# A change to a kernel

A Trainium2 kernel in raw Bass. Each change is traced through the code before it is run; then its result is given, and at the end why.

## The inputs

From the reference program:

~~~python
D_MODEL = 1024
BATCH = 1
SEQ = 1024
DEPTH = 2
DEC_BATCH = 8
DEC_SEQ = 1
PAST_LEN = 4096
PAGE_SIZE = 128
N_EVEN = (DEPTH + 1) // 2
N_ODD = DEPTH // 2
MIX_W = D_MODEL
A_W = MIX_W // 2
B_W = MIX_W - A_W
H_B = 8
HD_B = B_W // H_B
CONV_A_W = 3
Q_BLOCK = 128
E_IN = 3 * A_W + 3 * B_W + H_B
C_W = MIX_W // 2
H_C = 4
DK_C = C_W // H_C
CHUNK = 128
P_W = MIX_W - C_W
POOL_WINDOWS = (2, 4, 8, 16)
POOL_G = P_W // len(POOL_WINDOWS)
POOL_PREV = max(POOL_WINDOWS) - 1
O_IN = 4 * C_W + 2 * H_C + P_W
D_FF = ((8 * D_MODEL // 3 + 127) // 128) * 128
FFN_CONV_W = 3
EPS = 1e-6
kernel_name = 'hybrid_conv_fox_mlstm_pool_step'
~~~

The reference program's inputs, by name, type and shape:

~~~text
x_prompt: float32 [1, 1024, 1024]
x_sample: float32 [8, 1, 1024]
cache_k: float32 [1, 320, 128, 8, 64]
cache_v: float32 [1, 320, 128, 8, 64]
cache_logf: float32 [1, 320, 128, 8]
state_conv_a: float32 [1, 8, 2, 512]
state_mlstm_c: float32 [1, 8, 4, 128, 128]
state_mlstm_n: float32 [1, 8, 4, 128]
state_mlstm_m: float32 [1, 8, 4]
state_pool: float32 [1, 8, 15, 512]
state_ffn_conv: float32 [2, 8, 2, 2816]
page_table: int32 [8, 32]
norm_mix: float32 [2, 1024]
norm_ffn: float32 [2, 1024]
norm_final: float32 [1024]
w_in_even: float32 [1, 1024, 3080]
b_forget_even: float32 [1, 8]
conv_a: float32 [1, 3, 512]
w_out_even: float32 [1, 1024, 1024]
w_in_odd: float32 [1, 1024, 2568]
b_igate_odd: float32 [1, 4]
b_fgate_odd: float32 [1, 4]
w_pool_odd: float32 [1, 4, 128, 128]
pool_scale_odd: float32 [1, 512]
w_out_odd: float32 [1, 1024, 1024]
w_up: float32 [2, 1024, 5632]
ffn_conv_w: float32 [2, 3, 2816]
ffn_conv_b: float32 [2, 2816]
w_down: float32 [2, 2816, 1024]
~~~

## The kernel

This version passes the check below. Parts that the changes do not touch are left out, as marked.

~~~python
from contextlib import ExitStack
import numpy as np
import concourse.bass as bass
from concourse import mybir
F32 = mybir.dt.float32
F32R = mybir.dt.float32r
I32 = mybir.dt.int32
ALU = mybir.AluOpType
ACT = mybir.ActivationFunctionType
AX = mybir.AxisListType
RMAX = bass.bass_isa.ReduceOp.max
P = 128
D = 1024
ND = D // P
TP = 1024
NB = TP // P
B = 8
T = TP + B
BANKS = 3
TC = T // BANKS
PAGES = 32
PG = 4
GROUPS = B * PAGES // PG
HB, HD = 8, 64
HC, DK = 4, 128
NW = 4
# ... lines 27 to 29 left out
SLOTS = 3
# ... lines 31 to 48 left out
CVW = 2 + T + 6
# ... lines 50 to 57 left out
T_N0, T_GE, T_IE = 0, 1, 2
# ... lines 59 to 103 left out
ORDER = attention_order()
ROUNDS = []
for _k in range(HB * NB):
    ROUNDS.append((ROUNDS[-1] if ROUNDS else 0) + BLOCKS[_k % NB] // 4 + 1)
PT_ROUNDS = ROUNDS[-1]
# ... lines 109 to 119 stand in the diff
    if not isinstance(value, int) or value > 0:
        eng.wait_ge(sem, value)
class Own:
    def __init__(self, eng, sem):
        self.eng, self.sem, self.n = eng, sem, 0
# ... lines 125 to 133 left out
def trunk(nc, a, o):
    with ExitStack() as ctx:
        E = ctx.enter_context
        def sb(name, shape, dt=F32):
            return E(nc.sbuf_tensor(name, shape, dt))
        def sem(name):
            return E(nc.semaphore(name))
        XT = sb("XT", [P, ND, T])
        with nc.sbuf_tensor("HF", [P, 2, ND * T], F32) as HF:
# ... lines 143 to 149 left out
        with nc.sbuf_tensor("KT", [P, NW, T], F32) as KT:
            pass
        KLO = sb("KLO", [P, NW, T], F32R)
        with nc.sbuf_tensor("QT", [P, NW, T], F32) as QT:
            pass
        with nc.sbuf_tensor("QLO", [P, NW, T], F32R) as QLO:
# ... lines 156 to 158 left out
        SCR = sb("SCR", [P, B, PAGES, HB])
        QB = sb("QB", [P, 2, NW * P])
        with nc.sbuf_tensor("GA", [HB, T], F32) as GA:
            pass
        FHI = sb("FHI", [HB, T], F32R)
        with nc.sbuf_tensor("GB", [HB, T], F32) as GB:
# ... lines 165 to 179 left out
        MX = sb("MX", [P, B, HB])
        MXA = sb("MXA", [P, B, HB])
        RSS = MX
# ... lines 183 to 193 left out
        with nc.sbuf_tensor("PW", [P, NW, P], F32) as PW:
            pass
        KTMP = sb("KTMP", [P, 2, PAGES, HB])
        SBC = sb("SBC", [P, HC, 3, B])
        G = [E(nc.psum_tensor(f"G{s}", [P, BANKS, 512], F32)) for s in range(2)]
        M0 = E(nc.psum_tensor("M0", [P, 512], F32))
        M1 = E(nc.psum_tensor("M1", [P, 512], F32))
        XF = XT[:].rearrange("p c t -> p (c t)")
        KF = KT[:].rearrange("p c t -> p (c t)")
        VF = VTOK[:].rearrange("p c t -> p (c t)")
        GF = [g[:].rearrange("p a b -> p (a b)") for g in G]
# ... lines 205 to 213 stand in the diff
        LG = VF[:, 0:2048].rearrange("p (s q h) -> p s q h", s=2, h=HB)
        LT = VF[:, 2048:4096].rearrange("p (s h g) -> p s h g", s=2, h=HB)
        TMP = [XT[:, 4], XT[:, 5]]
        CVX = XF[:, 6 * T:6 * T + CVW]
        NEGF = [XT[:, 4, 0:TP], XT[:, 7, 0:TP]]
        SC = [XT[:, 5], XT[:, 6]]
        PTS = [WRAW[:, 0], WRAW[:, 1]]
# ... lines 221 to 228 stand in the diff
        HR = [VF[:, 0:T], VF[:, T:2 * T]]
        PX = XF[:, 0:PXW]
        PD = [XF[:, PXW:2 * PXW], XF[:, 2 * PXW:3 * PXW]]
        SX = XF[:, 3 * PXW:3 * PXW + B * 16].rearrange("p (b r) -> p b r", r=16)
        PZ = [XT[:, 6], XT[:, 7]]
        C0 = HF[:, 0, 0:HC * B * DK].rearrange("p (s e) -> p s e", e=DK)
        VB = HF[:, 1, 0:B * 512].rearrange("p (b f) -> p b f", b=B)
        AROW, MROW = GA[0:HC, 0:TP], GB[0:HC, 0:TP]
        TROW = SCR[:].rearrange("p b g h -> p (b g h)")[0:HC, 0:T]
        MAXROW = TROW[:, 0:TP]
        SPOOL = SCR[:].rearrange("p b g h -> p (b g h)")[:, 1548:1548 + NW * B * PREV].rearrange(
# ... lines 240 to 251 left out
        def by3(x):
            return x.rearrange("p (b t) -> p b t", b=BANKS)
# ... lines 254 to 256 left out
        par_in = sem("par_in")
        pages_in = sem("pages_in")
        fpar_in = sem("fpar_in")
        loaded = sem("loaded")
        qrow_sbuf = sem("qrow_sbuf")
# ... lines 262 to 277 stand in the diff
        fout_ready = sem("fout_ready")
        outs = sem("outs")
        fpb_ready = sem("fpb_ready")
# ... lines 281 to 319 left out
        ssum = sem("ssum")
        qk_new = sem("qk_new")
# ... lines 322 to 328 left out
        back_lo = sem("back_lo")
        back_lo_dve = sem("back_lo_dve")
# ... lines 331 to 361 left out
        back_hi = sem("back_hi")
# ... lines 363 to 366 left out
        sshift = sem("sshift")
        sprob = sem("sprob")
# ... lines 369 to 384 left out
        kd_mul = sem("kd_mul")
        k_mul = sem("k_mul")
        k_added = sem("k_added")
        cvx_zero = sem("cvx_zero")
        smax_ready = sem("smax_ready")
        smax_all = sem("smax_all")
# ... lines 391 to 396 left out
        def _(sp):
            sp.dma_start(XT[:, :, 0:TP], a["xp"]).then_inc(x_in, 16)
            sp.dma_start(XT[:, :, TP:T], a["xs"]).then_inc(x_in, 16)
            sp.dma_start(CON[:], a["con"]).then_inc(par_in, 16)
            sp.dma_start(PT[:], a["pt"]).then_inc(pages_in, 16)
            sp.dma_start(GWR[:], a["gw"]).then_inc(par_in, 16)
            sp.dma_start(PRM[:], a["prm"]).then_inc(par_in, 16)
            sp.dma_start(SELC[:], a["selc"]).then_inc(par_in, 16)
            sp.dma_start(FPRM[:], a["fprm"][0]).then_inc(fpar_in, 16)
            def bcast_row(t, row):
                return t[bass.ds(row, 1), :].to_broadcast([P, NW * P])
            def pages_of(g):
                return nc.values_load_multi_w_load_instructions(
                    PT[0:1, g * PG:(g + 1) * PG], engines=(mybir.EngineType.SP,), min_val=0,
                    max_val=a["ck"].shape[0] - 1,
# ... lines 412 to 449 stand in the diff
            sp.dma_start(XT[:, :, 0:TP], a["xp"]).then_inc(x_in, 16)
            sp.dma_start(XT[:, :, TP:T], a["xs"]).then_inc(x_in, 16)
            sp.wait_ge(fout_ready, NF)
# ... lines 453 to 455 left out
            sp.wait_ge(h_raw, 3 * BANKS * ND)
# ... lines 457 to 463 left out
            sp.wait_ge(tile_done, T_P[3] + 1)
            sp.dma_start(C0, a["c0"]).then_inc(c0_in, 16)
            for b in range(B):
                sp.dma_start(VB[:, b], bcast_row(o["v_scr"], b)).then_inc(vb_in, 16)
# ... lines 468 to 476 left out
            sp.wait_ge(cst_ready, HC * NB)
# ... lines 478 to 492 left out
        def _(pe):
# ... lines 494 to 499 left out
            def unit(u, t, free, lo):
                slot = u % SLOTS
                pe.wait_ge(w_lo, lo)
                wait(pe, tile_free[t % 2], free)
# ... lines 504 to 506 left out
                mm.then_inc(tile_done, 1)
            def plain_unit(u, t):
                unit(u, t, t // 2, u + 1)
            def norm(n):
                t = T_N[n]
                pe.wait_ge(sq_summed, (n + 1) * (ND - 1))
                wait(pe, tile_free[t % 2], t // 2)
                for b in range(BANKS):
                    pe.matmul(psum_tile(t)[:, b], ones, third(ACC, b), start=True, stop=True
                              ).then_inc(tile_done if b == BANKS - 1 else sq_psum, 1)
# ... lines 517 to 521 left out
            def normed_tiles(n, tiles):
# ... lines 523 to 525 left out
                for b in range(BANKS):
                    for k in range(ND):
                        pe.wait_ge((h_lo_dve, h_lo_pool)[k % 2], (n * BANKS + b) * (ND // 2) + k // 2 + 1)
                        for t, out, weights, _ in tiles:
# ... lines 530 to 533 left out
                            if b == BANKS - 1 and k == ND - 1:
                                mm.then_inc(tile_done, 1)
            def first_tiles(order, tiles):
                for t, _, _, ready in tiles:
                    pe.wait_ge(*ready)
                    pe.wait_ge(tile_free[t % 2], t // 2)
                for n, (k, waits) in enumerate(order):
                    for done, value in waits:
                        pe.wait_ge(done, value)
                    for t, out, weights, _ in tiles:
                        mm = passes(out, *weights(k), HHI[:, k], HLO[:, k], n == 0, n == ND - 1)
                        if n == ND - 1:
                            mm.then_inc(tile_done, 1)
            def values_turned(j, layer):
                t = (T_IE if layer == 0 else T_IO) + 8 + j
                pe.wait_ge(tile_free[t % 2], freed(t))
                for r in range(2):
                    n = (layer * NW + j) * 2 + r
                    wait(pe, vt_sbuf, n)
# ... lines 553 to 556 left out
            def forgets_turned(r):
# ... lines 558 to 560 left out
                wait(pe, lt_sbuf, r)
# ... lines 562 to 564 left out
            def forgets_summed(r):
# ... lines 566 to 568 left out
                wait(pe, bias_sbuf, r)
# ... lines 570 to 576 left out
            pe.wait_ge(par_in, 16 * PAR_LOADS)
            norm(0)
            normed_tiles(0, [gate_tile(0, T_GE), unit_tile(U_IE, T_IE)])
            for u in range(24):
# ... lines 581 to 586 left out
                if u == 4:
                    pe.wait_ge(lt_sbuf, 4)
                    for s in range(2):
                        pe.wait_ge(tile_free[s], freed(T_IE + 2 + s))
                    for j in range(NW):
                        mm = pe.transpose(M0[0:B, j * P:(j + 1) * P], QT[:, j, TP:T], ident)
# ... lines 593 to 595 left out
                    values_turned(u - 9, 0)
            def values(g):
                b, p0 = g // 8, (g % 8) * PG
                if g == 0:
# ... lines 600 to 609 stand in the diff
                pe.wait_ge(v_masked, b + 1)
                for c in range(NW):
                    mm = pe.matmul(M0[:, 64 + b * NW + c:65 + b * NW + c], VM[b % 2][:, c * P:(c + 1) * P],
                                   ones[:, 0:1], start=True, stop=True)
# ... lines 614 to 628 left out
            def sample_sums():
                pe.wait_ge(ssum, 1)
                pe.wait_ge(qk_new, 1)
# ... lines 632 to 638 left out
            def turns(h, qb, k):
                pe.wait_ge(p_ready, k + 1)
                for r in range(qb // 4 + 1):
                    n = rounds[0]
                    wait(pe, pt_sbuf, n - 1)
# ... lines 644 to 648 left out
            def results(h, qb, k, batch=None):
                pe.wait_ge(pt_sbuf, ROUNDS[k])
                wait(pe, o_sbuf, k)
# ... lines 652 to 662 left out
            for x, item in enumerate(ORDER):
                wait(pe, s_free[x % 2], x // 2)
# ... lines 665 to 675 left out
                else:
# ... lines 677 to 682 left out
                    pe.wait_ge(o_sbuf, (2 * j + 2) * NB)
# ... lines 684 to 689 left out
                k = item[1] * NB + item[2]
                for g in range(VALUES[k - 1] if k else 0, VALUES[k]):
                    values(g)
                if len(late) == 2:
                    results(*late.pop(0), BATCH_SUMMED.get(k))
                late.append((item[1], BLOCKS[item[2]], k))
# ... lines 696 to 703 stand in the diff
            def mlp(layer):
                tb, ub = T_F[layer], U_F[layer]
                norm(2 * layer + 1)
                def down(t, u, plus, hid):
                    pe.wait_ge(hid_lo, hid)
                    for m in range(ND):
                        tt = t + m
                        pe.wait_ge(tile_free[tt % 2], plus(tt // 2))
                        for jj in range(2):
                            slot = (u + jj) % SLOTS
                            mm = passes(psum_tile(tt), WHI[:, slot, m * P:(m + 1) * P], WLO[:, slot, m * P:(m + 1) * P],
                                        HIDH[:, jj], HIDL[:, jj], jj == 0, jj == 1)
                        mm.then_inc(tile_done, 1)
# ... lines 717 to 730 left out
            for u in range(20):
# ... lines 732 to 748 left out
                if u == 15:
                    pe.wait_ge(vrow_sbuf, 1)
                    pe.wait_ge(srows_ready, 1)
                    for h in range(HC):
                        mm = pe.matmul(M0[:, h * 3 * B:(h + 1) * 3 * B], ident[0:HC, h:h + 1].to_broadcast([HC, P]),
                                       SROWS[:].rearrange("p k b -> p (k b)")[:, 0:3 * B], start=True, stop=True)
                    mm.then_inc(srows_psum, 1)
# ... lines 756 to 762 stand in the diff
                            mm = pe.matmul(psum_tile(t)[:, c], PW[:, g], PZ[g % 2][:, c * TC:(c + 1) * TC],
                                           start=True, stop=True)
                        mm.then_inc(tile_done, 1)
            def sample_results(b):
# ... lines 767 to 771 left out
                for h in range(HC):
                    mm = pe.matmul(M0[:, 192 + h * B + b:193 + h * B + b], C0[:, b * HC + h], QT[:, h, TP + b:TP + b + 1],
# ... lines 774 to 778 left out
            def chunk_in(i):
                ch, h = divmod(i, HC)
                cols = slice(ch * P, (ch + 1) * P)
                wait(pe, xa_sbuf, i - 1)
# ... lines 783 to 787 left out
                pe.transpose(x[:, 3 * P:4 * P], KT[:, h, cols], ident).then_inc(xa_psum, 1)
            def chunk_out(i):
# ... lines 790 to 793 left out
                wait(pe, cst_ready, i - 3)
                wait(pe, hc_ready, i - 1)
                wait(pe, cst_ready, i - 1)
# ... lines 797 to 812 left out
            pe.wait_ge(hc_ready, HC * NB)
            pe.wait_ge(cst_ready, HC * NB)
# ... lines 815 to 822 left out
        def _(act):
            own = Own(act, own_act)
            A = nc.scalar.activation
            def load(u):
                if u < U_END:
                    wait(act, w_lo, u - SLOTS + 1)
# ... lines 829 to 833 left out
            def high(u):
                if u < U_END:
                    act.wait_ge(w_loaded[u % SLOTS], 16 * (u // SLOTS + 1))
                    if u >= SLOTS:
                        act.wait_ge(tile_done, last_tile(u - SLOTS) + 1)
# ... lines 839 to 843 left out
            def evacuate(out, t, func=ACT.Copy, rows=P, **kw):
                act.wait_ge(tile_done, t + 1)
# ... lines 846 to 855 left out
            def norm(n, halves=True):
# ... lines 857 to 859 left out
                for b in range(BANKS):
                    if b < BANKS - 1:
                        act.wait_ge(sq_psum, n * (BANKS - 1) + b + 1)
                    else:
                        act.wait_ge(tile_done, t + 1)
                    A(third(RSTD, b), psum_tile(t)[:, b], ACT.Sqrt, bias=PRM[:, O_EPS:O_EPS + 1], scale=1.0 / D
                      ).then_inc(tile_free[t % 2] if b == BANKS - 1 else std_ready, 1)
                if halves:
                    for b in range(BANKS):
                        for c in range(ND):
                            act.wait_ge(h_raw, (n * BANKS + b) * ND + c + 1)
# ... lines 871 to 881 left out
            act.wait_ge(par_in, 16 * PAR_LOADS)
# ... lines 883 to 891 left out
            def forgets_summed(r):
                half, hq = r // 2, r % 2
                act.wait_ge(bias_psum, r + 1)
                A(SCR[:, half * 4:half * 4 + 4, :, hq * 4:hq * 4 + 4].rearrange("p b g h -> p h (b g)"),
                  M1[:].rearrange("p (h g) -> p h g", g=P), ACT.Copy).then_inc(bias_sbuf, 1)
            norm(0)
            t = T_GE
            act.wait_ge(tile_done, t + 1)
# ... lines 900 to 908 left out
            for u in range(24):
# ... lines 910 to 912 left out
                elif u < 8:
                    evacuate(KT[:, j], t)
                    act.dma_start(o["k"][j], KT[:, j]).then_inc(act_outs, 16)
# ... lines 916 to 947 left out
            def pair_high(j):
                A(KHI[j][:, 0:TP], KT[:, j, 0:TP], ACT.Copy).then_inc(att_in_hi, 1)
                A(QHI[j][:, 0:TP], QT[:, j, 0:TP], ACT.Copy).then_inc(att_in_hi, 1)
# ... lines 951 to 958 left out
            def turned(h, qb, k):
                for r in range(qb // 4 + 1):
# ... lines 961 to 963 left out
                    wait(act, o_done, k - 1)
                    A(PTS[k % 2][:, r * 512:r * 512 + w], G[n % 2][:, 2, 0:w], ACT.Copy).then_inc(pt_sbuf, 1)
                    rounds[0] = n + 1
            def result(h, qb, k):
                act.wait_ge(rsum_ready, k + 1)
                act.wait_ge(o_done, k + 1)
                if h >= 2 and h % 2 == 0:
                    act.wait_ge(s_done, ORDER.index(("t", h // 2 - 1)) + 1)
                A(OT[:, qb, (h % 2) * HD:(h % 2 + 1) * HD], M0[:, 0:HD], ACT.Copy, scale=FMX[:, 3, k % 4:k % 4 + 1]
                  ).then_inc(o_sbuf, 1)
            def conv_back(j):
                act.wait_ge(a_saved, 16 * NW)
                act.dma_start(QT[:, j, 0:TP], o["a_scr"][j][:, 0:TP]).then_inc(back_in[j], 16)
                act.dma_start(AS[:, j], o["a_scr"][j][:, TP:T]).then_inc(back_in[j], 16)
            def conv_high(j):
                act.wait_ge(back_in[j], 32)
                A(HHI[:, j, 0:TP], QT[:, j, 0:TP], ACT.Copy).then_inc(back_hi, 1)
            late = []
# ... lines 982 to 988 stand in the diff
                    act.wait_ge(s_done, x + 1)
                    A(NEGF[h % 2], GF[x % 2][:, 0:TP], ACT.Copy).then_inc(s_free[x % 2], 1)
                    return
                if item[0] == "s":
                    k = item[1] * NB + item[2]
                    n = (BLOCKS[item[2]] + 1) * P
                    act.wait_ge(sc_ready, k + 1)
                    wait(act, rsum_ready, k - 3)
                    A(SC[k % 2][:, 0:n], SC[k % 2][:, 0:n], ACT.Exp, bias=FMX[:, 1, k % 4:k % 4 + 1],
                      accum_out=FMX[:, 2, k % 4:k % 4 + 1]).then_inc(p_ready, 1)
                    if late:
                        turned(*late[-1])
                    if len(late) == 2:
                        result(*late.pop(0))
                    late.append((item[1], BLOCKS[item[2]], k))
                    return
                j = item[1]
                if x == len(ORDER) - 1:
                    turned(*late[1])
                    conv_back(j)
# ... lines 1009 to 1015 stand in the diff
                act.wait_ge(s_done, x + 1)
# ... lines 1017 to 1037 stand in the diff
            load(U_OE + 3)
            load(U_OE + 4)
            def project(u, t, n):
                for m in range(ND):
                    act.wait_ge(tile_done, t + m + 1)
# ... lines 1043 to 1046 left out
            def mlp(layer):
                tb, ub = T_F[layer], U_F[layer]
                norm(2 * layer + 1)
                def gate(jj, t, done, free, conv):
                    act.wait_ge(tile_done, done)
                    wait(act, conv_done, conv)
                    wait(act, fout_ready, conv)
# ... lines 1054 to 1061 left out
                for jj in range(2):
# ... lines 1063 to 1066 left out
                    act.wait_ge(tile_done, t + 2)
# ... lines 1068 to 1071 left out
                def step(i):
                    def used_at(u, done):
                        if isinstance(i, int):
                            act.wait_ge(tile_done, done)
# ... lines 1076 to 1078 left out
                        act.wait_ge(tile_done, done)
# ... lines 1080 to 1101 left out
                act.wait_ge(tile_done, tb + 12 * FI)
# ... lines 1103 to 1107 left out
            act.wait_ge(tile_done, t + 1)
# ... lines 1109 to 1111 left out
            for u in range(20):
# ... lines 1113 to 1142 left out
                if u == 4:
                    act.wait_ge(acol_psum, 1)
                    A(ACOL[:].rearrange("p c h -> p (c h)"), M0[:, 0:NB * HC], ACT.Copy).then_inc(acol_ready, 1)
# ... lines 1146 to 1148 left out
                if u == 5:
                    act.wait_ge(sgate_args, 1)
                    A(SROWS[:, 0:3].rearrange("p k b -> p (k b)"), SROWS[:, 4:7].rearrange("p k b -> p (k b)"),
                      ACT.Exp).then_inc(srows_ready, 1)
# ... lines 1153 to 1164 left out
            def chunk_in(i):
# ... lines 1166 to 1168 left out
                wait(act, kw_ready, i - 1)
                wait(act, hc_ready, i - 3)
# ... lines 1171 to 1176 left out
                A(w[:, 0:P], w[:, 0:P], ACT.Exp, bias=ACOL[:, ch, h:h + 1]).then_inc(w_exp, 1)
# ... lines 1178 to 1182 left out
            for i in range(HC * NB):
                if i >= 1:
                    wait(act, apv_ready, i - HC + 1)
# ... lines 1186 to 1188 left out
                if i in (8, 10, 12, 14):
                    c = i // 2 - 4
                    act.wait_ge(pool_back, 16)
                    A(HHI[:, NW + c], HF[:, 1, (NW + c) * T:(NW + c + 1) * T], ACT.Copy).then_inc(back_hi, 1)
            chunk_out(HC * NB - 1)
            act.wait_ge(hc_ready, HC * NB)
# ... lines 1195 to 1208 left out
        def _(dve):
# ... lines 1210 to 1213 left out
            def add_square(n, c):
# ... lines 1215 to 1217 left out
                TT(ACC, ACC, SQ[c % 2], ALU.add).then_inc(sq_summed, 1)
            def norm(n):
# ... lines 1220 to 1222 left out
                if n == 0:
                    dve.wait_ge(par_in, 16 * PAR_LOADS)
                def inverse(b):
                    if b < BANKS - 1:
                        dve.wait_ge(std_ready, n * (BANKS - 1) + b + 1)
# ... lines 1228 to 1230 left out
                def low(b, c):
                    dve.wait_ge(h_hi, (n * BANKS + b) * ND + c + 1)
# ... lines 1233 to 1236 left out
                if n == 4:
                    for b in range(BANKS):
                        inverse(b)
                    for c in range(ND):
                        STT(out=XT[:, c], in0=XT[:, c], scalar=gain(c), in1=RSTD, op0=ALU.mult, op1=ALU.mult
                            ).then_inc(y_ready, 1)
                    return
                for b in range(BANKS):
                    inverse(b)
                    for c in range(ND):
                        if c >= 4:
                            dve.wait_ge((h_lo_dve, h_lo_pool)[c % 2], (n * BANKS + b) * (ND // 2) + (c - 4) // 2 + 1)
                        STT(out=third(HN[c % 4], b), in0=third(XT[:, c], b), scalar=gain(c), in1=third(RSTD, b),
                            op0=ALU.mult, op1=ALU.mult).then_inc(h_raw, 1)
# ... lines 1251 to 1257 stand in the diff
                    if g % 8 == 0:
                        dve.wait_ge(qb_loaded, 16 * (b + 1))
# ... lines 1260 to 1278 stand in the diff
                nc.vector.tensor_reduce(KTMP[:, (g // 8) % 2, at:at + 2].rearrange("p g h -> p (g h)"),
                                        pages.rearrange("p g (h d) -> p (g h) d", d=HD),
                                        AX.X, ALU.add).then_inc(summed, 1)
            norm(0)
            dve.wait_ge(logf_in, 32)
            nc.vector.tensor_reduce(TOT[:], LG.rearrange("p s q h -> p s h q"), AX.X, ALU.add).then_inc(tot_ready, 1)
            dve.wait_ge(logsig_in, 1)
            STT(out=GA[:], in0=GA[:], scalar=0.0, in1=GB[:], op0=ALU.min, op1=ALU.subtract).then_inc(logf_ready, 1)
            dve.wait_ge(logf_ready, 1)
            nc.vector.tensor_tensor_scan(GB[:, 0:TP], ones[0:HB, 0:1].to_broadcast([HB, TP]), GA[:, 0:TP], 0.0,
                                         ALU.mult, ALU.subtract).then_inc(fcum_ready, 1)
# ... lines 1290 to 1299 left out
            for u in range(24):
# ... lines 1301 to 1304 left out
                if u >= 12 and kind == 1:
# ... lines 1306 to 1312 left out
                    dve.wait_ge(tile_done, t + 1)
# ... lines 1314 to 1322 left out
                if u >= 12 and kind == 2:
                    dve.wait_ge(tile_done, t + 1)
# ... lines 1325 to 1330 left out
            def inverse(k):
                dve.wait_ge(p_ready, k + 1)
                wait(dve, o_sbuf, k - 3)
                nc.vector.reciprocal(FMX[:, 3, k % 4:k % 4 + 1], FMX[:, 2, k % 4:k % 4 + 1]).then_inc(rsum_ready, 1)
            def attend(x):
                h, step = ORDER[x][1:]
                k, n = h * NB + step, (BLOCKS[step] + 1) * P
                if step == 0:
                    xn = ORDER.index(("n", h))
                    dve.wait_ge(s_free[xn % 2], xn // 2 + 1)
                if k >= 2:
                    dve.wait_ge(pt_psum, ROUNDS[k - 2])
                dve.wait_ge(s_done, x + 1)
                nc.vector.tensor_tensor_reduce(SC[k % 2][:, 0:n], GF[x % 2][:, 0:n], NEGF[h % 2][:, 0:n], 1.0,
                                               -3.0e38, ALU.add, ALU.max, FMX[:, 0, k % 4:k % 4 + 1]
                                               ).then_inc(s_free[x % 2], 1)
                dve.wait_ge(s_free[x % 2], x // 2 + 1)
                TS(FMX[:, 1, k % 4:k % 4 + 1], FMX[:, 0, k % 4:k % 4 + 1], -1.0, None, ALU.mult).then_inc(sc_ready, 1)
                if k:
                    inverse(k - 1)
                return h, step, k
            dve.wait_ge(act_outs, 16 * (NW + 1))
            dve.wait_ge(att_in_hi, 1)
            TT(FLO[:, 0:TP], GB[:, 0:TP], FHI[:, 0:TP].bitcast(F32), ALU.subtract).then_inc(att_in_lo, 1)
# ... lines 1355 to 1374 stand in the diff
                dve.wait_ge(fin_psum, 1)
                dve.wait_ge(v_summed, B)
                for par in range(2):
                    r = slice(64 * par, 64 * par + 64)
                    by_b = lambda v: v.rearrange("p b (c two) -> p c b two", two=2)[:, :, :, par]
                    own.link(nc.vector.tensor_copy(c4(2)[r], by_b(MXA[r])))
                    own.link(nc.vector.tensor_copy(c4(3)[r], by_b(M1[r, 64:128].rearrange("p (b h) -> p b h", b=B))))
                dve.wait_ge(o_sbuf, HB * NB)
                own.link(nc.vector.tensor_copy(c4(8), M0[:, 64:64 + NW * B].rearrange("p (b c) -> p c b", b=B)))
                own.link(nc.vector.tensor_copy(SM[:, 9], M1[:, 160:192]))
                own.link(TT(SM[:, 1], M1[:, 128:160], SM[:, 9], ALU.subtract))
                own.link(TT(SM[:, 9], SM[:, 1], SM[:, 2], ALU.max))
                own.link(TT(SM[:, 4], SM[:, 2], SM[:, 9], ALU.subtract))
                TT(SM[:, 5], SM[:, 1], SM[:, 9], ALU.subtract).then_inc(fin_args, 1)
            def sample_attention():
# ... lines 1390 to 1396 left out
                TT(SM[:, 10], SM[:, 8], SM[:, 9], ALU.mult).then_inc(fin_att, 1)
                dve.wait_ge(fin_att, 1)
                dve.wait_ge(fin_hi, 1)
                TT(HLO[:, NW:ND, TP:T], c4(10), HHI[:, NW:ND, TP:T].bitcast(F32), ALU.subtract).then_inc(sfeat, 1)
            def masked(b):
                if b == 0:
                    dve.wait_ge(vmask_ready, 1)
                wait(dve, v_summed, b - 1)
                dve.wait_ge(v_used, 8 * (b + 1))
                heads = VMASK[:].rearrange("p (h a) -> p h a", a=1).to_broadcast([P, HB, HD])
# ... lines 1407 to 1416 stand in the diff
                        pair_low((h + 1) // 2)
                    continue
                j = item[1]
                if x == len(ORDER) - 1:
                    inverse(HB * NB - 1)
                    masked(B - 1)
# ... lines 1423 to 1429 stand in the diff
                dve.wait_ge(att_hi, j + 1)
                TT(HLO[:, NW + j, 0:TP], GF[x % 2][:, 0:TP], HHI[:, NW + j, 0:TP].bitcast(F32), ALU.subtract
                   ).then_inc(s_free[x % 2], 1)
            def add_tile(t, m, n):
                free(TT(by3(XT[:, m]), by3(XT[:, m]), psum_tile(t + m), ALU.add), t + m)
                if n and m >= 2:
                    add_square(n, m - 1)
            def residual(t, loads, n):
                dve.wait_ge(x_in, loads)
                for m in range(ND):
                    dve.wait_ge(tile_done, t + m + 1)
                    add_tile(t, m, n)
            residual(T_OE, 64, 1)
            def mlp(layer):
                tb, n0 = T_F[layer], layer * NF
                norm(2 * layer + 1)
                def up(jj, t, gate_free, fpb, up_done, silu, hid):
# ... lines 1447 to 1453 left out
                    dve.wait_ge(tile_done, up_done)
                    wait(dve, hid_lo, hid)
                    free(TT(by3(HR[jj]), psum_tile(t + 1), by3(CC[jj]), ALU.mult), t + 1)
                def down(t, done, n=None):
                    for m in range(ND):
                        dve.wait_ge(tile_done, done(m))
# ... lines 1460 to 1471 left out
                for jj in range(2):
                    dve.wait_ge(hid_hi, n0 + NF - 1 + jj)
                    TT(HIDL[:, jj], HR[jj], HIDH[:, jj].bitcast(F32), ALU.subtract).then_inc(hid_lo, 1)
# ... lines 1475 to 1482 left out
            TT(AROW, AROW, BROW, ALU.subtract).then_inc(arow_ready, 1)
# ... lines 1484 to 1492 left out
            TS(SROWS[:, 6], SROWS[:, 3], -1.0, None, ALU.mult).then_inc(sgate_args, 1)
# ... lines 1494 to 1502 left out
            TT(hb(2), hb(1), QT[:, :, TP:T], ALU.mult).then_inc(qn_ready, 1)
            for g, win in enumerate(WINS):
                t = T_P[g]
                if g >= 2:
                    dve.wait_ge(tile_done, T_PM[g - 2] + 1)
# ... lines 1508 to 1524 left out
            def chunk_in(i):
                ch, h = divmod(i, HC)
                x, w, e = XA[i % 2], XW[i % 2], XE[i % 4]
                wait(dve, y_psum, i - 1)
# ... lines 1529 to 1535 left out
                TS(w[:, 3 * P:4 * P], x[:, 3 * P:4 * P], WG[:, i % 2:i % 2 + 1], None, ALU.mult).then_inc(kw_ready, 1)
            def chunk_out(i):
# ... lines 1538 to 1540 left out
                STT(out=CST[:, h], in0=CST[:, h], scalar=e[:, P - 1:P], in1=y[:, 2 * P:3 * P + 1], op0=ALU.mult,
                    op1=ALU.add).then_inc(cst_ready, 1)
                own.link(TT(e[:, 2 * P:3 * P], e[:, 2 * P:3 * P], e[:, P:2 * P], ALU.max))
                own.link(nc.vector.reciprocal(e[:, 2 * P:3 * P], e[:, 2 * P:3 * P]))
                TT(HCT[:, h, ch * P:(ch + 1) * P], y[:, 0:P], e[:, 2 * P:3 * P], ALU.mult).then_inc(hc_ready, 1)
            def sample_results():
# ... lines 1547 to 1552 left out
                TT(HCT[:, :, TP:T], hb(3), hb(4), ALU.mult).then_inc(hcs_ready, 1)
            dve.wait_ge(tile_done, T_PM[3] + 1)
# ... lines 1555 to 1565 left out
            dve.wait_ge(hc_ready, HC * NB)
            dve.wait_ge(c_new, B)
            for c in range(NW):
                TT(HCT[:, c], HCT[:, c], XT[:, c], ALU.mult).then_inc(hc_gated, 1)
                if c % 2:
                    dve.wait_ge(hc_gated, c)
                    dve.wait_ge(hc_hi, c)
                    TT(HLO[:, c - 1], HCT[:, c - 1], HHI[:, c - 1].bitcast(F32), ALU.subtract).then_inc(hc_lo, 1)
# ... lines 1574 to 1577 left out
        def _(pool):
            TT = nc.gpsimd.tensor_tensor
            def low(u, value=None):
                if u < U_END or value is not None:
                    pool.wait_ge(w_hi, u + 1 if value is None else value)
                    s = u % SLOTS
                    TT(WLO[:, s], WRAW[:, s], WHI[:, s].bitcast(F32), ALU.subtract).then_inc(w_lo, 1)
            def norm(n):
                for b in range(BANKS):
                    for c in range(1, ND, 2):
                        pool.wait_ge(h_hi, (n * BANKS + b) * ND + c + 1)
# ... lines 1589 to 1597 left out
            pool.wait_ge(par_in, 16 * PAR_LOADS)
            own.link(TT(VMASK[:], ident[:, 0:HB], ident[:, VB_ROWS + HB:VB_ROWS + 2 * HB], ALU.add))
            for j in range(2, PG):
                at = j * (VB_ROWS + HB)
                ins = TT(VMASK[:], VMASK[:], ident[:, at:at + HB], ALU.add)
                if j < PG - 1:
# ... lines 1604 to 1607 left out
            TT(GWL[:], GWR[:], GWH[:].bitcast(F32), ALU.subtract).then_inc(gw_lo, 1)
            for u in range(SLOTS):
                low(u)
            norm(0)
# ... lines 1612 to 1621 stand in the diff
                for g in range(key, key + K_PLAN.get(u, 0)):
                    key_products(g)
                key += K_PLAN.get(u, 0)
                low(U_IE + u + SLOTS)
            for g in range(GROUPS - K_LATE, GROUPS):
                key_products(g)
            pool.wait_ge(smax_ready, 1)
            nc.gpsimd.partition_all_reduce(MXA[:].rearrange("p b h -> p (b h)"), MX[:].rearrange("p b h -> p (b h)"),
# ... lines 1630 to 1636 stand in the diff
            TT(HLO[:, 0:NW, TP:T], AS[:], HHI[:, 0:NW, TP:T].bitcast(F32), ALU.subtract).then_inc(back_lo, 1)
            for m in range(ND):
                low(U_OE + m + SLOTS)
            def mlp(layer):
# ... lines 1641 to 1643 left out
                pool.wait_ge(tile_done, T_N[2 * layer + 1] + 1)
# ... lines 1645 to 1651 left out
                def params(i, silu):
                    wait(pool, silu_done, silu)
                    wait(pool, fout_ready, silu)
# ... lines 1655 to 1665 left out
                def hidden(jj, hi):
                    pool.wait_ge(hid_hi, hi)
                    TT(HIDL[:, jj], HR[jj], HIDH[:, jj].bitcast(F32), ALU.subtract).then_inc(hid_lo, 1)
# ... lines 1669 to 1716 left out
            for b in range(B):
# ... lines 1718 to 1721 left out
                TT(old, old, new, ALU.add).then_inc(c_new, 1)
            for c in range(NW):
                pool.wait_ge(back_hi, NW + 2 + c)
                TT(HLO[:, NW + c], HF[:, 1, (NW + c) * T:(NW + c + 1) * T], HHI[:, NW + c].bitcast(F32), ALU.subtract
                   ).then_inc(back_lo, 1)
            for c in (1, 3):
                pool.wait_ge(hc_gated, c + 1)
                pool.wait_ge(hc_hi, c + 1)
                TT(HLO[:, c], HCT[:, c], HHI[:, c].bitcast(F32), ALU.subtract).then_inc(hc_lo_pool, 1)
# ... lines 1731 to 1799 left out
def kernel(**inputs):
# ... lines 1801 to 1828 left out
    kp, ks = tokens(g["k"])
# ... lines 1830 to 1848 left out
~~~

## The check

Each version is built for the chip and then run in the instruction-level simulator with its race detector on. The run must end, and the outputs must be finite and agree with the reference within bounds. A version can fail by a data race, a semaphore race, a deadlock, NaN or inf, wrong values, a read of memory that it has not written, or a refusal by the build. The simulator fills memory that was never written with NaN and refuses most reads of bytes that still belong to an earlier tile.

## Change 1, to the kernel above

~~~diff
--- before.py
+++ after.py
@@ -109,11 +109,15 @@
 PAR_LOADS = 4
 ACT_OUTS = 8
 KD = 2
+KSLOTS = 4
+VSLOTS = 5
 VB_ROWS = P // PG
-K_PLAN = {u: (4 if u < 9 else 3) for u in range(5, 24)}
+K_PLAN = {u: 3 if u < 12 else (3, 0, 2)[(u - 12) % 3] for u in range(5, 24)}
 K_LATE = GROUPS - sum(K_PLAN.values())
 EARLY = K_LATE + 1
-VALUES = [max(0, -(-(_k + 1 - EARLY) * GROUPS // (HB * NB - EARLY))) for _k in range(HB * NB)]
+K_FIRST = GROUPS - K_LATE
+V_FIRST = EARLY + 2
+VALUES = [max(0, -(-(_k + 1 - V_FIRST) * GROUPS // (HB * NB - V_FIRST))) for _k in range(HB * NB)]
 BATCH_MASKED = {min(_k for _k in range(HB * NB) if VALUES[_k] >= 8 * (_b + 1)) + 1: _b for _b in range(B - 1)}
 BATCH_SUMMED = {_k + 1: _b for _k, _b in BATCH_MASKED.items()}
 def wait(eng, sem, value):
@@ -205,9 +209,14 @@
         ident = CON[:, C_ID]
         ones = CON[:, C_ONE]
         RING = XF[:, 0:2 * PG * 512].rearrange("p (s g f) -> p s g f", s=2, g=PG)
-        KDS = [RING[:, s, 0:KD] for s in range(2)]
-        KPS = [RING[:, s, KD:PG] for s in range(2)] + [
-            XF[:, 6 * T + CVW:6 * T + CVW + (PG - KD) * 512].rearrange("p (g f) -> p g f", f=512)]
+        def pages_at(x, at, n):
+            return x[:, at:at + n * 512].rearrange("p (g f) -> p g f", f=512)
+        def key_pages(g):
+            if g < K_FIRST:
+                return RING[:, g % 2, 0:KD], (RING[:, g % 3, KD:PG] if g % 3 < 2
+                                              else pages_at(XF, 6 * T + CVW, PG - KD))
+            return (pages_at(XF, g % KSLOTS * KD * 512, KD),
+                    pages_at(HF[:, 0], g % KSLOTS * (PG - KD) * 512, PG - KD))
         SQ = [KT[:, 0], KT[:, 1]]
         ACC, RSTD = KT[:, 2], KT[:, 3]
         HN = [QT[:, c] for c in range(4)]
@@ -221,8 +230,8 @@
         OT = WRAW[:, 2].rearrange("p (q f) -> p q f", f=P)
         KHI = [HHI[:, NW + j] for j in range(NW)]
         QHI = [HLO[:, NW + j] for j in range(NW)]
-        VSLOT = [RING[:, 0], RING[:, 1]] + [
-            HF[:, 1, s * PG * 512:(s + 1) * PG * 512].rearrange("p (g f) -> p g f", g=PG) for s in range(2)]
+        VSLOT = [pages_at(x, at, PG) for x, at in ((HF[:, 1], 0), (HF[:, 1], PG * 512), (XF, 0), (XF, PG * 512),
+                                                   (HF[:, 0], T))]
         VM = [QB[:, 0], QB[:, 1]]
         CV = [KF[:, 0:CVW], KF[:, CVW:2 * CVW]]
         CC = [KF[:, 2 * CVW:2 * CVW + T], VF[:, 2 * T:3 * T]]
@@ -262,16 +271,14 @@
         row_dram = sem("row_dram")
         qb_loaded = sem("qb_loaded")
         h_raw = sem("h_raw")
-        kd_loaded = [sem(f"kd_loaded{s}") for s in range(2)]
+        k_loaded = [sem(f"k_loaded{s}") for s in range(KSLOTS)]
         kd_red = sem("kd_red")
-        kp_loaded = [sem(f"kp_loaded{s}") for s in range(3)]
         kp_red = sem("kp_red")
-        v_loaded = [sem(f"v_loaded{s}") for s in range(4)]
+        v_loaded = [sem(f"v_loaded{s}") for s in range(VSLOTS)]
         tile_done = sem("tile_done")
         v_used = sem("v_used")
         v_masked = sem("v_masked")
         vmask_ready = sem("vmask_ready")
-        pw_in = sem("pw_in")
         q_psum = sem("q_psum")
         p_ready = sem("p_ready")
         pt_psum = sem("pt_psum")
@@ -412,38 +419,58 @@
                     skip_runtime_bounds_check_because="the DMA that takes it checks it against the cache's bounds")[1]
             def page_in(cache, page, dst, loaded):
                 sp.dma_start(dst, cache[bass.ds(page, 1)].rearrange("a p f -> (a p) f")).then_inc(loaded, 16)
+            def keys_in(g):
+                pages = pages_of(g)
+                kd, kp = key_pages(g)
+                if g < K_FIRST:
+                    wait(sp, kd_red, g - 1)
+                elif g < K_FIRST + KSLOTS:
+                    sp.wait_ge(kd_red, min(g - 1, K_FIRST))
+                    sp.wait_ge(kp_red, min(g - 1, K_FIRST))
+                else:
+                    sp.wait_ge(kd_red, g - KSLOTS + 1)
+                for j in range(KD):
+                    page_in(a["ck"], pages[j], kd[:, j], k_loaded[g % KSLOTS])
+                if g < K_FIRST:
+                    wait(sp, kp_red, g - 2)
+                elif g < K_FIRST + KSLOTS:
+                    sp.wait_ge(tile_done, T_IE + 24)
+                else:
+                    sp.wait_ge(kp_red, g - KSLOTS + 1)
+                for j in range(KD, PG):
+                    page_in(a["ck"], pages[j], kp[:, j - KD], k_loaded[g % KSLOTS])
+            sp.wait_ge(h_raw, BANKS * ND)
+            sp.wait_ge(pages_in, 16)
+            for g in range(2):
+                keys_in(g)
             sp.wait_ge(qrow_sbuf, 1)
             sp.dma_start(o["q_scr"], SROW[:]).then_inc(row_dram, 16)
             sp.wait_ge(row_dram, 16)
-            sp.dma_start(QB[:, 0], bcast_row(o["q_scr"], 0)).then_inc(qb_loaded, 16)
-            sp.wait_ge(h_raw, BANKS * ND)
-            sp.wait_ge(pages_in, 16)
-            for g in range(GROUPS):
-                if g % 8 == 3 and g // 8 + 1 < B:
+            for b in range(2):
+                sp.dma_start(QB[:, b], bcast_row(o["q_scr"], b)).then_inc(qb_loaded, 16)
+            for g in range(2, GROUPS):
+                keys_in(g)
+                if g % 8 == 5 and 2 <= g // 8 + 1 < B:
                     b = g // 8 + 1
+                    sp.wait_ge(kd_red, 8 * (b - 1))
+                    sp.wait_ge(kp_red, 8 * (b - 1))
                     sp.wait_ge(qb_loaded, b * 16)
                     sp.dma_start(QB[:, b % 2], bcast_row(o["q_scr"], b)).then_inc(qb_loaded, 16)
-                pages = pages_of(g)
-                wait(sp, kd_red, g - 1)
-                for j in range(KD):
-                    page_in(a["ck"], pages[j], KDS[g % 2][:, j], kd_loaded[g % 2])
-                wait(sp, kp_red, g - 2)
-                for j in range(KD, PG):
-                    page_in(a["ck"], pages[j], KPS[g % 3][:, j - KD], kp_loaded[g % 3])
             for g in range(GROUPS):
                 pages = pages_of(g)
                 if g < 2:
-                    sp.wait_ge(kd_red, GROUPS - 1 + g)
+                    sp.wait_ge(tile_done, T_IE + 24)
+                elif g < 4:
+                    sp.wait_ge(kd_red, GROUPS - 2 * (3 - g))
+                elif g < 5:
                     sp.wait_ge(kp_red, GROUPS)
-                elif g == 2:
-                    sp.wait_ge(tile_done, T_IE + 24)
-                elif g > 3:
-                    sp.wait_ge(v_used, g - 3)
+                else:
+                    sp.wait_ge(v_used, g - VSLOTS + 1)
                 for j in range(PG):
-                    page_in(a["cv"], pages[j], VSLOT[g % 4][:, j], v_loaded[g % 4])
-                if g == 3:
+                    page_in(a["cv"], pages[j], VSLOT[g % VSLOTS][:, j], v_loaded[g % VSLOTS])
+                if g == 4:
                     sp.wait_ge(k_added, B)
-                    sp.dma_start(PW[:], a["pw"]).then_inc(pw_in, 16)
+                    sp.dma_start(PW[:], a["pw"]).then_inc(par_in, 16)
             sp.wait_ge(v_used, GROUPS)
             sp.wait_ge(p_ready, HB * NB)
             sp.wait_ge(pt_psum, PT_ROUNDS)
@@ -600,10 +627,10 @@
                     pe.wait_ge(sprob, 1)
                 if g % 8 == 0:
                     wait(pe, v_masked, b)
-                pe.wait_ge(v_loaded[g % 4], 16 * PG * (g // 4 + 1))
+                pe.wait_ge(v_loaded[g % VSLOTS], 16 * PG * (g // VSLOTS + 1))
                 weights = SCR[:, b, p0:p0 + PG].rearrange("p g h -> p (g h)")
                 for j in range(PG):
-                    mm = pe.matmul(M1[j * VB_ROWS:(j + 1) * VB_ROWS, :], weights, VSLOT[g % 4][:, j],
+                    mm = pe.matmul(M1[j * VB_ROWS:(j + 1) * VB_ROWS, :], weights, VSLOT[g % VSLOTS][:, j],
                                    start=g % 8 == 0, stop=g % 8 == 7)
                 mm.then_inc(v_used, 1)
             def value_sum(b):
@@ -696,8 +723,8 @@
             pe.wait_ge(sfeat, 1)
             for s in range(2):
                 pe.wait_ge(s_free[s], (len(ORDER) + 1 - s) // 2)
-            first_tiles([(4, []), (5, []), (6, []), (7, []), (1, [(back_lo, NW // 2 + 1), (back_lo_dve, 1)]),
-                         (2, [(back_lo_dve, 2)]), (0, []), (3, [])],
+            first_tiles([(4, []), (5, []), (6, []), (7, []), (0, [(back_lo, NW // 2 + 1)]), (3, []),
+                         (1, [(back_lo_dve, 1)]), (2, [(back_lo_dve, 2)])],
                         [unit_tile(U_OE + m, T_OE + m) for m in range(2)])
             for m in range(2, ND):
                 plain_unit(U_OE + m, T_OE + m)
@@ -756,7 +783,7 @@
                 if u >= 17:
                     for g in ([u - 17] if u < 19 else [2, 3]):
                         t = T_PM[g]
-                        pe.wait_ge(pw_in, 16)
+                        pe.wait_ge(par_in, 16 * (PAR_LOADS + 1))
                         pe.wait_ge(pz_ready, g + 1)
                         pe.wait_ge(tile_free[t % 2], t // 2)
                         for c in range(BANKS):
@@ -982,7 +1009,7 @@
             def attend(x):
                 item = ORDER[x]
                 if item == ("s", HB - 1, 4):
-                    conv_high(2)
+                    conv_high(0)
                 if item[0] == "n":
                     h = item[1]
                     wait(act, sc_ready, NB * (h - 1))
@@ -1009,7 +1036,8 @@
                     result(*late[0])
                     result(*late[1])
                     act.wait_ge(v_summed, B)
-                    conv_high(0)
+                    conv_high(3)
+                    conv_high(1)
                     act.wait_ge(fin_args, 1)
                     A(SM[:, 6:8].rearrange("p k f -> p (k f)"), SM[:, 4:6].rearrange("p k f -> p (k f)"), ACT.Exp
                       ).then_inc(fin_exp, 1)
@@ -1017,21 +1045,19 @@
                 A(HHI[:, NW + j, 0:TP], GF[x % 2][:, 0:TP], ACT.Copy).then_inc(att_hi, 1)
                 if x < len(ORDER) - 1:
                     conv_back(j)
-                if j == 2:
-                    conv_high(1)
             act.wait_ge(a_saved, 16 * NW)
-            for x in range(1 + EARLY):
+            for x, item in enumerate(ORDER):
                 attend(x)
-            act.wait_ge(sshift, 1)
-            flat = SCR[:].rearrange("p b g h -> p (b g h)")
-            A(flat, flat, ACT.Exp).then_inc(sprob, 1)
-            for j in range(1, NW):
-                pair_high(j)
-            for x in range(1 + EARLY, len(ORDER)):
-                attend(x)
+                if item[0] == "s":
+                    if item[1] % 2 and item[2] == 0 and item[1] + 1 < HB:
+                        pair_high((item[1] + 1) // 2)
+                    if item[1] * NB + item[2] == EARLY:
+                        act.wait_ge(sshift, 1)
+                        flat = SCR[:].rearrange("p b g h -> p (b g h)")
+                        A(flat, flat, ACT.Exp).then_inc(sprob, 1)
             act.wait_ge(fin_att, 1)
             A(HHI[:, NW:ND, TP:T], SM[:, 10].rearrange("p (c b) -> p c b", c=NW), ACT.Copy).then_inc(fin_hi, 1)
-            conv_high(NW - 1)
+            conv_high(2)
             A(HHI[:, 0:NW, TP:T], AS[:], ACT.Copy).then_inc(back_hi, 1)
             act.wait_ge(o_done, HB * NB)
             act.wait_ge(att_hi, NW)
@@ -1251,7 +1277,7 @@
                         if c % 2:
                             low(b, c - 1)
             def key_group(g):
-                b, slot = g // 8, g % 2
+                b = g // 8
                 if g < GROUPS:
                     if g == 0:
                         dve.wait_ge(bias_sbuf, 4)
@@ -1260,19 +1286,19 @@
                         wait(dve, kd_mul, g)
                         nc.vector.tensor_copy(M1[:], QB[:, b % 2]).then_inc(q_psum, 1)
                         dve.wait_ge(q_psum, b + 1)
-                    dve.wait_ge(kd_loaded[slot], 16 * KD * (g // 2 + 1))
-                    ring = KDS[slot]
+                    dve.wait_ge(k_loaded[g % KSLOTS], 16 * PG * (g // KSLOTS + 1))
+                    ring = key_pages(g)[0]
                     TT(ring, ring, M1[:].rearrange("p (a f) -> p a f", a=1).to_broadcast([P, KD, NW * P]), ALU.mult
                        ).then_inc(kd_mul, 1)
                 if g:
-                    key_sums(g - 1, KPS[(g - 1) % 3], KD, k_mul, kp_red)
+                    key_sums(g - 1, key_pages(g - 1)[1], KD, k_mul, kp_red)
                     if g % 8 == 0:
                         dve.wait_ge(kp_red, g)
                         dve.wait_ge(kd_red, g)
                         TT(SCR[:, b - 1], SCR[:, b - 1], KTMP[:, (b - 1) % 2], ALU.add).then_inc(k_added, 1)
                 if g < GROUPS:
                     wait(dve, k_added, b - 1)
-                    key_sums(g, KDS[slot], 0, kd_mul, kd_red)
+                    key_sums(g, ring, 0, kd_mul, kd_red)
             def key_sums(g, pages, p0, multiplied, summed):
                 dve.wait_ge(multiplied, g + 1)
                 at = (g % 8) * PG + p0
@@ -1355,20 +1381,20 @@
             pair_low(0)
             dve.wait_ge(w_lo, U_OE + SLOTS)
             dve.wait_ge(a_saved, 16 * NW)
-            for s in range(EARLY):
-                attend(1 + s)
-                if s < K_LATE:
-                    key_group(GROUPS - K_LATE + s)
-            key_group(GROUPS)
-            dve.wait_ge(k_added, B)
-            nc.vector.tensor_reduce(MX[:], SCR[:].rearrange("p b g h -> p b h g"), AX.X, ALU.max).then_inc(smax_ready, 1)
-            dve.wait_ge(smax_all, 1)
-            TT(SCR[:], SCR[:], MXA[:].rearrange("p b (a h) -> p b a h", a=1).to_broadcast([P, B, PAGES, HB]),
-               ALU.subtract).then_inc(sshift, 1)
             c4 = lambda k: SM[:, k].rearrange("p (c b) -> p c b", c=NW)
-            TT(c4(0), QT[:, :, TP:T], KT[:, :, TP:T], ALU.mult).then_inc(qk_new, 1)
-            dve.wait_ge(sprob, 1)
-            nc.vector.tensor_reduce(RSS[:], SCR[:].rearrange("p b g h -> p b h g"), AX.X, ALU.add).then_inc(ssum, 1)
+            def sample_max():
+                key_group(GROUPS)
+                dve.wait_ge(k_added, B)
+                nc.vector.tensor_reduce(MX[:], SCR[:].rearrange("p b g h -> p b h g"), AX.X, ALU.max
+                                        ).then_inc(smax_ready, 1)
+            def sample_shift():
+                dve.wait_ge(smax_all, 1)
+                TT(SCR[:], SCR[:], MXA[:].rearrange("p b (a h) -> p b a h", a=1).to_broadcast([P, B, PAGES, HB]),
+                   ALU.subtract).then_inc(sshift, 1)
+                TT(c4(0), QT[:, :, TP:T], KT[:, :, TP:T], ALU.mult).then_inc(qk_new, 1)
+            def sample_norm():
+                dve.wait_ge(sprob, 1)
+                nc.vector.tensor_reduce(RSS[:], SCR[:].rearrange("p b g h -> p b h g"), AX.X, ALU.add).then_inc(ssum, 1)
             def sample_weights():
                 dve.wait_ge(smax_all, 1)
                 dve.wait_ge(vts_ready, NW)
@@ -1407,10 +1433,18 @@
                 TT(VM[b % 2].rearrange("p (h d) -> p h d", d=HD), M1[:].rearrange("p (h d) -> p h d", d=HD), heads,
                    ALU.mult).then_inc(v_masked, 1)
             for x, item in enumerate(ORDER):
-                if item[0] == "n" or x <= EARLY:
+                if item[0] == "n":
                     continue
                 if item[0] == "s":
                     h, step, k = attend(x)
+                    if k < K_LATE:
+                        key_group(K_FIRST + k)
+                    elif k == K_LATE:
+                        sample_max()
+                    elif k == EARLY:
+                        sample_shift()
+                    elif k == V_FIRST:
+                        sample_norm()
                     if k in BATCH_MASKED:
                         masked(BATCH_MASKED[k])
                     if h % 2 and step == 2 and h + 1 < HB:
@@ -1423,7 +1457,7 @@
                     sample_weights()
                     dve.wait_ge(v_used, GROUPS)
                     for n, c in enumerate((1, 2)):
-                        dve.wait_ge(back_hi, n + 1)
+                        dve.wait_ge(back_hi, n + 3)
                         TT(HLO[:, c, 0:TP], QT[:, c, 0:TP], HHI[:, c, 0:TP].bitcast(F32), ALU.subtract
                            ).then_inc(back_lo_dve, 1)
                     sample_attention()
@@ -1612,10 +1646,10 @@
             pool.wait_ge(h_raw, BANKS * ND)
             nc.gpsimd.memset(CVX[:, 0:2], 0.0).then_inc(cvx_zero, 1)
             def key_products(g):
-                    b, slot = g // 8, g % 3
+                    b = g // 8
                     pool.wait_ge(qb_loaded, 16 * (b + 1))
-                    pool.wait_ge(kp_loaded[slot], 16 * (PG - KD) * (g // 3 + 1))
-                    ring = KPS[slot]
+                    pool.wait_ge(k_loaded[g % KSLOTS], 16 * PG * (g // KSLOTS + 1))
+                    ring = key_pages(g)[1]
                     TT(ring, ring, QB[:, b % 2:b % 2 + 1, :].to_broadcast([P, PG - KD, NW * P]), ALU.mult).then_inc(k_mul, 1)
             key = 0
             for u in range(24):
@@ -1630,7 +1664,7 @@
                                            P, RMAX).then_inc(smax_all, 1)
             pool.wait_ge(v_used, GROUPS)
             for n, j in enumerate((0, 3)):
-                pool.wait_ge(back_hi, n + 3)
+                pool.wait_ge(back_hi, n + 1)
                 TT(HLO[:, j, 0:TP], QT[:, j, 0:TP], HHI[:, j, 0:TP].bitcast(F32), ALU.subtract
                    ).then_inc(back_lo, 1)
             pool.wait_ge(back_hi, NW + 1)
~~~

### Trace

1. Hunks in order.
   - Constants: `KSLOTS`, `VSLOTS`, `K_PLAN`, `K_FIRST`, `V_FIRST`, `VALUES`.
   - `key_pages` replaces `KDS`/`KPS`, over XF and HF[:,0]. `VSLOT` gets five places in HF[:,1], XF and HF[:,0].
   - Semaphores: `k_loaded[4]` replaces `kd_loaded`/`kp_loaded`, `v_loaded` has 5, and `pw_in` goes into `par_in`.
   - SP: `keys_in`, new QB load points, new waits for the value pages.
   - PE: the modulus in `values`, the `first_tiles` order, `par_in` for PW.
   - ACT: `conv_high` order becomes 0, 3, 1, 2; `pair_high` and the SCR exp move into the ORDER loop.
   - DVE: `key_group` indexing; the late key groups and `sample_max`/`sample_shift`/`sample_norm` move into the ORDER loop; the back_hi waits become `n + 3`.
   - Pool: `key_products` indexing; the back_hi waits become `n + 1`.

2. Constants. GROUPS = 8*32/4 = 64. K_PLAN gives 7*3 = 21 for u = 5..11 and 4*(3+0+2) = 20 for u = 12..23, 41 in all. So K_LATE = 23, EARLY = 24, K_FIRST = 41, V_FIRST = 26. VALUES[25] = 0, VALUES[26] = ceil(64/38) = 2, VALUES[63] = 64. DVE runs groups 41..63 at k = 0..22, `sample_max` at 23, the shift at 24 and the norm at 26. All groups are covered once, given that the elided projection loop follows `K_PLAN`.

3. Do the late key slots overlap live data? XF pages cover g%4*1024 up to 4096, below 4T = 4128, where NEGF and SC begin. HF[:,0] pages also end at 4096, below KHI at chunk 4. The old third place reached XT[:,7], which is NEGF[1], but only groups below 41 use it now. These areas are disjoint.

4. Changeover from the first layout, g = 41..44.
   - g = 41 writes XF 1024:2048, the old KP place of g%3 == 0, last group 39. The wait is kp_red >= 40.
   - g = 42 writes 2048:3072, the old KD of odd groups, last 39. The wait is kd_red >= 41.
   - g = 43 writes 3072:4096, KP of g%3 == 1, last 40. The wait is kp_red >= 41.
   - g = 44 writes 0:1024, KD of even groups, last 40. The wait is kd_red >= 41.
   - HF[:,0] is held by `sp.wait_ge(tile_done, T_IE + 24)`.

   Can kp_red reach 41 with 42 unloaded? `key_group(41)` needs only group 41 and then runs `key_sums(40)`, so it can.

5. Can `k_loaded` be met by a later group's increments? Group g+4 in the late layout waits for kd_red >= g+1. That follows the DVE wait `k_loaded[g % KSLOTS], 16 * PG * (g // KSLOTS + 1)`, so the full count of g has landed before any increment of g+4. In the early layout kd_red >= g+3 is stronger. Each DMA's full 16 is counted, as the Trainium skill's DMA page demands.

6. QB reload at g = 13: b = 2 overwrites slot 0 after kd_red and kp_red reach 8, the end of batch 0. At g = 45, b = 6 waits for 40. The last, at g = 53, waits for 48. Both readers of each old slot are finished.

7. Value slots. g = 0 and 1 use HF[:,1] after the last input projection tile. g = 2 uses XF 0:2048, key slots 0 and 1, last groups 60 and 61, with kd_red >= 62. g = 3 waits for 64. g = 4 uses HF[:,0] T:T+2048 after kp_red >= 64. g = 5 waits for v_used >= 1. The first reader, `values(0)` at k = 26, waits for `sprob`, which ACT gives after item k = 24.

8. Does ACT's `sshift` wait at k = 24 close a ring? ACT has already raised p_ready to 25 and run `turned` for 23. DVE's `sample_shift` follows `attend`, and `smax_all` needs only `smax_ready` from k = 23. DVE waits for `sprob` only at k = 26. No ring here.

9. The back_hi order. In ACT program order: `conv_high(0)` at ("s", 7, 4) gives 1. In the last item, after `v_summed`, `conv_high(3)` gives 2 and `conv_high(1)` gives 3. After the loop, `conv_high(2)` gives 4 and the AS copy gives 5. Pool's waits for chunks 0 and 3 are 1 and 2; DVE's for chunks 1 and 2 are 3 and 4. Values match chunks. HHI chunk 0 at ("s", 7, 4) lies outside value slot 4, which starts at T.

10. Does the value 4 arrive in time? DVE, at the last item, runs:
   - `sample_weights()`
   - `dve.wait_ge(v_used, GROUPS)`
   - for c = 1, `dve.wait_ge(back_hi, 3)`; for c = 2, `dve.wait_ge(back_hi, 4)`
   - only then `sample_attention()`

   `fin_att` is raised inside it: `TT(SM[:, 10], SM[:, 8], SM[:, 9], ALU.mult).then_inc(fin_att, 1)`.

   ACT, after its loop, runs `act.wait_ge(fin_att, 1)`, then the fin_hi copy, then `conv_high(2)`, which is the fourth increment of back_hi.

   So DVE waits for back_hi 4 before it can give fin_att, and ACT waits for fin_att before it gives back_hi 4.

11. Could another increment fill the fourth place? The AS copy follows `conv_high(2)` on the same queue. The copies at i in (8, 10, 12, 14) belong to the odd layer, later still. Pool's unchanged `back_hi, NW + 1` for AS confirms four convolution increments before it. The removed `if j == 2: conv_high(1)` was an early increment, and in the old code DVE needed only values 1 and 2 here, both before ACT's fin_att wait. The ring is new.

12. Other places. `first_tiles` asks back_lo >= 3 for chunk 0, which covers 0, 3 and AS, and back_lo_dve 1 and 2 for chunks 1 and 2; these are consistent. `par_in` >= 80 covers PW as a fifth load, issued after `k_added` reaches B, with the first four loads awaited long before. `pair_high` runs for j = 1, 2, 3 at heads 1, 3, 5, ahead of heads 2, 4, 6; its partner `pair_low` runs at step 2. The PE call site of `sample_sums` is left out and stays unjudged.

13. Weighing. No race or stale read was found in the printed page-slot changes. The ring between DVE's `back_hi >= 4` and ACT's `fin_att >= 1` depends on no timing and holds on every schedule at the end of the attention phase. The forecast is a deadlock: DVE stops before `sample_attention()`, ACT stops before `conv_high(2)`, and the rest of the engines wait behind them.

Verdict before the run: it deadlocks (chance of passing: 3 in 100).

### Result

The version failed with a semaphore race.

~~~text
SemaphoreRace: DVE (I-15793) waits for semaphore $107 qb_loaded >= 16, which can be met by SP (I-123) (incremented it to 16) and also by SP (I-124) (incremented it to 32): on hardware the wait may pass after either.
~~~

## Trying a fix

DVE's wait is the one of `key_group(0)`, `qb_loaded` >= 16. The new `for b in range(2)` makes SP issue both QB loads back to back: I-123 takes the count to 16, I-124 to 32. Packets of the second can fill the 16 while row 0 is incomplete. The removed code loaded row 1 only after `qb_loaded` reached 16; the reloads at g = 13 to 53 still wait for `b * 16`. SP must wait between the two loads, which keeps both early and also covers Pool's wait. Every printed `k_loaded` and `v_loaded` refill follows a wait that counts the former fill. Step 10's ring would remain: DVE needs `back_hi` 4 before `fin_att`, ACT the reverse. `conv_high(2)` therefore moves beside `conv_high(1)`, keeping increment order 0, 3, 1, 2.

~~~diff
--- before.py
+++ after.py
@@ -448,4 +448,5 @@
             sp.wait_ge(row_dram, 16)
             for b in range(2):
+                wait(sp, qb_loaded, b * 16)
                 sp.dma_start(QB[:, b], bcast_row(o["q_scr"], b)).then_inc(qb_loaded, 16)
             for g in range(2, GROUPS):
@@ -1039,4 +1040,5 @@
                     conv_high(3)
                     conv_high(1)
+                    conv_high(2)
                     act.wait_ge(fin_args, 1)
                     A(SM[:, 6:8].rearrange("p k f -> p (k f)"), SM[:, 4:6].rearrange("p k f -> p (k f)"), ACT.Exp
@@ -1058,5 +1060,4 @@
             act.wait_ge(fin_att, 1)
             A(HHI[:, NW:ND, TP:T], SM[:, 10].rearrange("p (c b) -> p c b", c=NW), ACT.Copy).then_inc(fin_hi, 1)
-            conv_high(2)
             A(HHI[:, 0:NW, TP:T], AS[:], ACT.Copy).then_inc(back_hi, 1)
             act.wait_ge(o_done, HB * NB)
~~~

Row 1's increments now follow row 0's full 16, so no wait for 16 can count them. `conv_high(2)` follows `v_summed`, when value slot 4 over HHI chunks 1 and 2 has been read, and `conv_back(2)` was issued at an earlier item, so `back_hi` 4 no longer depends on `fin_att`. The AS copy stays fifth. The risk is a further hidden race around the moved key groups or left-out PE lines; a pass is more likely than not. Chance of passing: 70 in 100.

The patched version deadlocked.

~~~text
DeadlockException: Deadlock detected!
simulate(): machine quiescent with 9 timeline(s) still parked — deadlock:
  Core 0: PE waits for DVE, DVE waits for PE.
  The program has branches, so an instruction said to be still to come may never run.
  Core 0: PE is stuck at I-6733 (EventSemaphore, just before kernel.py:634): v_masked (Sem122) is 0 and must be >= 1. DVE I-16641 (TensorTensor, kernel.py:1434) would add 1, but comes 6 instructions after I-16633, where DVE is stuck; 7 more instructions would add to it.
  Core 0: DVE is stuck at I-16633 (CustomDveAnt, kernel.py:1371): s_done (Sem170) is 37 and must be >= 38. PE I-6750 (Matmult, kernel.py:656) would add 1, but comes 15 instructions after I-6733, where PE is stuck; 38 more instructions would add to it.
[cut]
~~~

### A second try, on top of the first

The race is gone, and a deadlock it hid now shows; the first try did not look at `VALUES` overshoot. PE, before the matmul of `values`, waits for `v_masked` >= 1: that is `values(8)`. DVE's `masked(0)` stands behind an `attend` that needs `s_done` 38 from PE I-6750. The change's `VALUES[29]` is 7 and `VALUES[30]` is ceil(5 * 64 / 38) = 9, so PE takes group 8 at item 30, while `BATCH_MASKED` puts `masked(0)` after `attend` of item 31, whose scores PE has not issued. The old table met every multiple of 8 exactly. The same overshoot occurs wherever the new one steps over a multiple, as at k = 44 (31 to 32 is exact) and others. Capping each entry at the next batch end cures all places and keeps the keys. The message is cut after the PE and DVE entries.

~~~diff
--- before.py
+++ after.py
@@ -119,4 +119,5 @@
 V_FIRST = EARLY + 2
 VALUES = [max(0, -(-(_k + 1 - V_FIRST) * GROUPS // (HB * NB - V_FIRST))) for _k in range(HB * NB)]
+VALUES = [min(_v, (_u // 8 + 1) * 8) for _u, _v in zip([0] + VALUES[:-1], VALUES)]
 BATCH_MASKED = {min(_k for _k in range(HB * NB) if VALUES[_k] >= 8 * (_b + 1)) + 1: _b for _b in range(B - 1)}
 BATCH_SUMMED = {_k + 1: _b for _k, _b in BATCH_MASKED.items()}
~~~

`VALUES[30]` becomes 8, so group 8 runs at item 31, after that item's scores, which lets DVE reach `masked(0)`. Each later batch end is met in the same way, and the table still ends at 64. An item after a capped one may take three groups; five slots refill on `v_used` alone, so no ring follows. The risk is another fault later in the attention phase or in left-out lines. Chance of passing: 75 in 100.

The patched version passed the check.

The pass covers the added wait, the move of `conv_high(2)` and the capped table together; the patched version was not run on a chip, and the move of `conv_high(2)` was never tested alone. The lines that define `HHI` and raise `v_summed` are left out, so the first try's claim that slot 4 has been read by then rests on them. The patch cures the faults, and the two QB loads no longer overlap. "as at k = 44" is false: `VALUES[44]` is exactly 32. Besides k = 30, the overshoot occurs only at k = 49, from 39 to 41, which the cap covers.

## Why change 1 failed

Between DMAs on one semaphore, an increment that a `>=` wait does not count must be ordered after that wait or after the counted increments. The Trainium skill's DMA page says completions of two DMAs in flight on one semaphore add up, so stale partitions were seen; DVE could copy stale query data.

The deadlock's rule: an engine may not wait for a result whose producer first needs work that stands later in that engine's own queue.

The trace in hindsight. Step 6 went wrong. It began at "QB reload at g = 13", checked only that each old slot had been read, and never examined the initial pair of loads. Step 5 asked of `k_loaded` whether a later increment can meet a wait, but nobody asked it of `qb_loaded`.

Step 2 worked out a few entries of `VALUES` and the total of 64, but did not test where the table crosses multiples of 8, on which `BATCH_MASKED` rests. That deadlock stopped the run of the first patch in the middle of the attention phase.

The ring of steps 10 and 11 does stand in the printed failing code: DVE needs `back_hi` 4 before `sample_attention()`, and ACT waits for `fin_att` before `conv_high(2)`. No run reached it, because the reported race came first and the first patch removed it. The patched version lacks it, since all four `conv_high` calls precede ACT's `fin_att` wait. Step 13 went wrong in forecasting it as the failure: the race was reported first, and with the race removed DVE stopped well before the last item, at the `VALUES` overshoot.

To carry over. When a change prefetches a second buffer with a DMA on the same counting semaphore, check that the second issue is ordered after the earlier total has been reached or after every wait for that total, or that no reader waits for the lower total. When it changes the rate of a schedule table, check the entries at each batch boundary, not only the first and the last.
